# A change to a kernel

A Trainium2 kernel in raw Bass. Each change is traced through the code before it is run; then its result is given, and at the end why.

## The inputs

From the reference program:

~~~python
D_MODEL = 1024
BATCH = 1
SEQ = 512
DEPTH = 1
DEC_BATCH = 8
DEC_SEQ = 1
PAST_LEN = 2048
PAGE_SIZE = 128
HEAD_DIM = 64
N_HEADS = D_MODEL // HEAD_DIM
N_KV = 4
HPG = N_HEADS // N_KV
CMP_STRIDE = 16
CMP_BLOCK = 2 * CMP_STRIDE
CMP_HIDDEN = HEAD_DIM
SEL_BLOCK = 64
N_SELECT = 16
WINDOW = 512
Q_BLOCK = 128
S5_WIDTH = D_MODEL // 2
S5_CH = 16
S5_GROUPS = S5_WIDTH // S5_CH
S5_STATE = 64
D_FF = 4 * D_MODEL
D_Q = N_HEADS * HEAD_DIM
D_KV = N_KV * HEAD_DIM
D_IN = D_Q + 6 * D_KV + 3 * N_HEADS + S5_WIDTH + 2 * D_MODEL
SPLITS = [D_Q, D_Q + 6 * D_KV, D_Q + 6 * D_KV + 3 * N_HEADS, D_Q + 6 * D_KV + 3 * N_HEADS + S5_WIDTH]
EPS = 1e-6
NEG = -1e30
FORCE = 1e4
WIN_CACHE = min(WINDOW, PAST_LEN)
N_PAGES = PAST_LEN // PAGE_SIZE
N_PHYS = DEC_BATCH * N_PAGES + max(1, (DEC_BATCH * N_PAGES) // 4)
kernel_name = 'nsa_s5_gated_hybrid_step'
~~~

The reference program's inputs, by name, type and shape:

~~~text
x_prompt: float32 [1, 512, 1024]
x_sample: float32 [8, 1, 1024]
cache_kv_cmp: float32 [160, 128, 2, 4, 64]
cache_kv_slc: float32 [160, 128, 2, 4, 64]
state_kv_win: float32 [8, 512, 2, 4, 64]
state_s5: float32 [8, 32, 64, 2]
page_table: int32 [8, 16]
norm_mix_pre: float32 [1024]
norm_mix_post: float32 [1024]
norm_mlp_pre: float32 [1024]
norm_mlp_post: float32 [1024]
w_in: float32 [1024, 5168]
cmp_pe_k: float32 [32, 64]
cmp_w1_k: float32 [32, 64, 64]
cmp_w2_k: float32 [64, 64]
cmp_pe_v: float32 [32, 64]
cmp_w1_v: float32 [32, 64, 64]
cmp_w2_v: float32 [64, 64]
s5_a_re: float32 [32, 64]
s5_a_im: float32 [32, 64]
s5_log_dt: float32 [32]
s5_b_re: float32 [32, 64, 16]
s5_b_im: float32 [32, 64, 16]
s5_c_re: float32 [32, 16, 64]
s5_c_im: float32 [32, 16, 64]
s5_d: float32 [512]
s5_w_glu: float32 [512, 512]
s5_b_glu: float32 [512]
w_branch_nsa: float32 [1024, 1024]
w_branch_s5: float32 [512, 1024]
w_out: float32 [1024, 1024]
w_mlp_up: float32 [1024, 4096]
w_mlp_down: float32 [4096, 1024]
~~~

## The kernel

This version passes the check below. Parts that the changes do not touch are left out, as marked.

~~~python
from contextlib import ExitStack
import numpy as np
import concourse.bass as bass
from concourse import mybir
ALU = mybir.AluOpType
ACT = mybir.ActivationFunctionType
AX = mybir.AxisListType.X
F32 = mybir.dt.float32
BF16 = mybir.dt.bfloat16
I32 = mybir.dt.int32
P = 128
D = 1024
KD = D // P
T = 512
TT = T // P
NB = 8
NT = T + NB
HALF = NT // 2
PAGE = 128
N_PAGES = 16
N_PHYS = 160
NG, HPG, DH = 4, 4, 64
NH = NG * HPG
KVW = 2 * NG * DH
STRIDE = 16
NCH = N_PAGES * PAGE // STRIDE
NC = NCH - 1
NCP = T // STRIDE - 1
SELB = 64
NSEL = 33
TOPK = 16
WIN = 512
G5, N5, C5 = 32, 64, 16
NST = G5 // 2
FF = 4096
KF = FF // P
EPS = 1e-6
NEG = -1e30
FORCE = 1e4
C_KV = 1024
C_GN = C_KV + 3 * KVW
C_U = C_GN + 3 * NH
C_GM = C_U + 512
TWO_PI = 2.0 * np.pi
RND = 12582912.0
SLOT = 4096
NS = 3
CO_ID = 0
CO_MASK = CO_ID + P
CO_CMASK = CO_MASK + P
CO_ROWV = CO_CMASK + TT * NCP
CO_HSUM = CO_ROWV + TT
CO_HSUMT = CO_HSUM + 32
CO_BM = CO_HSUMT + P
CO_BMT = CO_BM + NB
CO_HM = CO_BMT + P
CO_ROW = CO_HM + NH
CO_GM16 = CO_ROW + 2
CO_PG = CO_GM16 + 4 * NB
CO_N = CO_PG + 4
# ... lines 61 to 78 left out
    j = np.arange(NSEL)
    tie = np.broadcast_to((j[None, :] < j[:, None]).astype(np.float32), (32, NSEL, NSEL)).copy()
    return c, tie
def stream_plan():
    plan = [("win", (C_U, 512), 1, 0)]
    plan += [("win", (C_KV + KVW * c, 512), 1, 0) for c in range(3)]
    plan += [("win", (C_GN, 3 * NH), 1, 0)]
    plan += [("q", (p,), 8, 0) for p in (1, 0)]
    plan += [("cmp", (NB, 0), 4, 0)]
    for b in range(NB):
        plan += [("cmp", (b, half), 0, 2) for half in range(2)]
    for q in range(4):
        plan += [("kpage", (q, bh), 8, 8) for bh in range(2)]
    plan += [("winrows", (0, bh), 4, 0) for bh in range(2)]
    for bh in range(2):
        plan += [("winrows", (1, bh), 4, 0)]
        plan += [("vpage", (q, bh), 16, 0) for q in range(4)]
    plan += [("glu", (), 1, 0)]
    plan += [("mix", (m,), 7, 0) for m in range(KD)]
    plan += [("out", (m,), 1, 0) for m in range(2)]
    plan += [("up", (m,), 1, 0) for m in range(KF // 4)]
    plan += [("down", (m,), 1, 0) for m in range(KD)]
    return plan
PLAN = stream_plan()
SLAB = {(k, a): n for n, (k, a, _, _) in enumerate(PLAN)}
def landed_counts(who):
    counts, total = [], [0] * NS
    for n, entry in enumerate(PLAN):
        total[n % NS] += 16 * entry[2 + who]
        counts.append(total[n % NS])
    return counts
LANDED = [landed_counts(0), landed_counts(1)]
def projection_units():
    u_tiles = [("gemm", ("win", (C_U, 512)), m, P, ("u", m)) for m in range(4)]
# ... lines 113 to 128 left out
HEAD_UNITS, REST_UNITS = projection_units()
N_UNITS_A = len(HEAD_UNITS) + len(REST_UNITS)
SLOT_AFTER = [i for i, unit in enumerate(REST_UNITS)
              if 5 <= i < 20 and i % 2 or unit == ("gemm", ("win", (C_GN, 3 * NH)), 0, 3 * NH, ("gn",))
              or unit[0] == "gemm" and unit[4][0] == "q"][:NST]
KV_TILES = [(c, m) for c in range(3) for m in range(4)]
def build(nc, a):
    with ExitStack() as ctx:
        def sb(name, shape, dt=F32):
            return ctx.enter_context(nc.sbuf_tensor(name, shape, dt))
        def sem(name):
            return ctx.enter_context(nc.semaphore(name))
# ... lines 141 to 144 left out
        hT = sb("hT", [P, KD, NT])
        QO = sb("QO", [P, 2 * KD * NT])
        KVU = sb("KVU", [P, 12 * NT])
        kvs = sb("kvs", [NB, 3 * KVW])
        R = sb("R", [P, 17920])
# ... lines 150 to 158 left out
        def tiny(n):
            used[0] += n
            assert used[0] <= 1696
            return small[:, used[0] - n:used[0]]
# ... lines 163 to 168 left out
        ssq, rstd = tiny(5), tiny(5)
        epsb = tiny(1)
        sqm = tiny(5 * KD).rearrange("p (t m) -> p t m", t=5)
# ... lines 172 to 184 left out
        PS = ctx.enter_context(nc.psum_tensor("PS", [P, 8, 512], F32))
# ... lines 186 to 201 left out
        yg_ready = sem("yg_ready")
        ssq_ready = sem("ssq_ready")
        root_ready = sem("root_ready")
        xn_ready = sem("xn_ready")
        xnt_full = sem("xnt_full")
        xnt_free = sem("xnt_free")
        pair_full = sem("pair_full")
        pair_free = sem("pair_free")
# ... lines 210 to 271 left out
        gain_in = sem("gain_in")
        x2_in = sem("x2_in")
        x1_ready = sem("x1_ready")
        f_ready = sem("f_ready")
        tie_in = sem("tie_in")
        od_ready = sem("od_ready")
        pcp_ready = sem("pcp_ready")
        vz_ready = sem("vz_ready")
# ... lines 280 to 288 left out
        BBT = R[:, 0:4096].rearrange("p (r i c) -> p r i c", r=2, i=NST)
        CCT = R[:, 4096:8192].rearrange("p (r i c) -> p r i c", r=2, i=NST)
        BBP = R[:, 8192:12288].rearrange("p (r i c) -> p r i c", r=2, i=NST)
        CCP = R[:, 12288:16384].rearrange("p (r i c) -> p r i c", r=2, i=NST)
        TAB = R[:, 8192:16384].rearrange("p (s r i t) -> p s r i t", s=2, r=2, i=4)
        WK = R[:, 16384:16896]
        STO = QO[0:9, KD * NT:KD * NT + 4096].rearrange("p (i c r) -> p i c r", i=NST, r=2)
# ... lines 296 to 301 left out
        BAS = KVU[:, 4 * NT:4 * NT + 2048].rearrange("p (r i t) -> p r i t", r=2, i=NST)
        BAK = R[:, 16896:17920].rearrange("p (r i t) -> p r i t", r=2, i=NST // 2)
# ... lines 304 to 308 left out
        XT = QO[:, KD * NT:KD * NT + 4096].rearrange("p (s c) -> p s c", s=8)
        w1c = R[:, 1536:3584].rearrange("p (k s h) -> p k s h", k=2, s=8)
        w2 = R[:, 3584:3648]
        SH = R[:, 3680:4192]
        PRE = R[:, 4192:4704]
        GEL = R[:, 4704:5216]
# ... lines 315 to 317 left out
        ROWST = R[:, 9824:9824 + 6144].rearrange("p (w c) -> p w c", w=3)
        QP = R[:, 9824:10336].rearrange("p (q b c) -> p q b c", q=2, b=NB)
        SA = R[:, 11872:13921]
        SW = R[:, 13921:14434]
        SC = R[:, 14434:14563]
        IMP = R[0:32, 14564:14697]
        SSEL = R[0:32, 14700:14733]
        SELX = R[:, 14740:14773]
        GH = R[:, 14780:14828]
        CMPA = R[0:32, 14828:15917].rearrange("p (j i) -> p j i", j=NSEL)
        CMPB = R[0:32, 1536:2625].rearrange("p (j i) -> p j i", j=NSEL)
        TIE = R[0:32, 2625:3714].rearrange("p (j i) -> p j i", j=NSEL)
        PTA = R[:, 1536:4096].rearrange("p (g c) -> p g c", c=P)
        PTN = R[0:NB, 4096:4352].rearrange("p (r c) -> p r c", r=2)
        PTC = R[:, 4352:4480]
        PNB = R[:, 4480:4496].rearrange("p (r b) -> p r b", r=2)
        OD = R[:, 4496:5008].rearrange("p (x d) -> p x d", d=DH)
        OS = R[:, 5008:5136].rearrange("p (b d) -> p b d", d=DH)
        KCZ = R[:, 16672:16796].rearrange("p (q j n) -> p q j n", q=2, j=2)
        PP = R[:, 9824:11872].rearrange("p (s r c) -> p s r c", s=2, r=2)
        PTP = R[:, 11872:13920].rearrange("p (s k c) -> p s k c", s=2, k=2)
        VZ = R[:, 0:1024].rearrange("p (g h d) -> p g h d", g=NG, h=HPG)
        PTPC = [R[:, c:c + 512].rearrange("p (g c) -> p g c", g=NG) for c in (14784, 15296, 15808, 1024)]
        PCF = R[:, 5216:5216 + TT * NH * 32].rearrange("p (t h n) -> p t h n", t=TT, h=NH)
        PCP = PCF[:, :, :, 0:NCP]
# ... lines 343 to 348 left out
        x1 = QO[:, 0:5 * D].rearrange("p (t d) -> p t d", d=D)
        xn2 = QO[:, 5 * D:7 * D].rearrange("p (s d) -> p s d", s=2)
        gain = QO[:, 7 * D:8 * D]
        sqj = KVU[:, 5 * D:5 * D + 5 * P].rearrange("p (t c) -> p t c", t=5)
        fT = R[:, 0:KF * NT].rearrange("p (k t) -> p k t", t=NT)
        def slab(n):
            return stream[:, n % NS, :]
        def slab_page(arg, x, keys):
            b = 2 * (x // 4) + arg[1] if keys else 4 * arg[1] + x // 4
            return b * N_PAGES + 4 * arg[0] + x % 4
        def wait_slab(eng, n):
            if PLAN[n][2]:
                eng.wait_ge(slab_in[n % NS], LANDED[0][n])
            if PLAN[n][3]:
                eng.wait_ge(rows_in[n % NS], LANDED[1][n])
        def pair(u):
            return PS[:, 2 * (u % 2):2 * (u % 2) + 2, :]
        def halves(ap):
            return ap.rearrange("p (h t) -> p h t", h=2)
        UA = N_UNITS_A
        U_GLU = UA
        U_MIX = U_GLU + 4
        U_OUT = U_MIX + 4 * KD
        U_UP = U_OUT + 2 * KD
        U_DOWN = U_UP + KF
        CB = [NB] + list(range(NB))
        CW = [(0, NB, 0, kind) for kind in range(2)]
        CW += [(1 + b, b, half, kind) for b in range(NB) for half in range(2) for kind in range(2)]
        KR = [(q, 2 * jj + bh, p) for q in range(5) for bh in range(2) for p in range(2) for jj in range(4)]
        TASKS = [(t, p, h, r, 2 if t < 2 else 1) for t in range(TT) for p in range(2)
                 for h in range(0, HPG, 2 if t < 2 else 1) for r in range(2)]
        NTK = len(TASKS)
        R_SE, R_IMP, R_SEL, R_SA = 9, 14, 30, 73
        R_CS = [34 + 10 * t for t in range(TT)]
        R_CE = [r + 5 for r in R_CS]
        PT_BANK = (5, 6, 7, 5, 6, 7, 5, 6, 7, 5)
        V_STEPS = [(kind, bh, q) for bh in range(2) for kind, q in
                   [("own", 0), ("win", 0)] + [("page", q) for q in range(4)]]
        V_AT = {1 + 4 * i: step for i, step in enumerate(V_STEPS)}
        def softmaxes(n):
            nx = TASKS[n][4]
            return [(nx * j + x, x, j, 256 * x) for x in range(nx) for j in range(2)]
        def score_block(n, j, c0):
            t = TASKS[n][0]
            return PS[:, 2 * (n % 2) + j, c0:c0 + P * (t + 1)]
        def scale_probs(eng, n, i, x, j, c0):
            t, p, h, r, nx = TASKS[n]
            col = 3 * ((2 * p + j) * HPG + h + x) + 1 + r
            k = 4 * (n % 2) + i
            S = PP[:, n % 2, j, c0:c0 + P * (t + 1)]
            return eng.tensor_scalar(S, S, ainv[:, k:k + 1], gtm[:, t, col:col + 1], ALU.mult, ALU.mult)
        def blocks(n, ap, w):
            if TASKS[n][4] == 1:
                return ap[:, 0:w].unsqueeze(1)
            return ap.rearrange("p (x c) -> p x c", x=2)[:, :, 0:w]
        def out_block(n):
            t, p, h, r, nx = TASKS[n]
            return oT[:, 4 * p + h:4 * p + h + nx, P * t:P * t + P]
        OUT_ORDER = [("g", 0)]
# ... lines 408 to 412 left out
        def _(sp):
            sp.dma_start(consts[:, :], a["consts"]).then_inc(consts_in, 16)
            def par(dst, src):
                sp.dma_start(dst, src, allow_slow_non_contiguous=True).then_inc(par_in, 16)
# ... lines 417 to 437 left out
            def compression_weights():
                sp.wait_ge(bu_full, NST)
                for k, kv in enumerate("kv"):
                    w1 = a[f"cmp_w1_{kv}"].rearrange("(f q s) (e i) h -> f q i (s e) h", f=2, q=4, e=2)
                    pe_ = a[f"cmp_pe_{kv}"].rearrange("(f q s) (e i) -> q i f (s e)", f=2, q=4, e=2)
                    for q in range(4):
                        for f in range(2):
                            col = 64 * (f ^ k)
                            sp.dma_start(w1c[32 * q:32 * q + 32, k, :, col:col + 64], w1[f, q]).then_inc(w1_in, 16)
                            sp.dma_start(peT[32 * q:32 * q + 32, k, f], pe_[q, :, f],
                                         allow_slow_non_contiguous=True).then_inc(w1_in, 16)
                    sp.dma_start(w2[64 * k:64 * k + 64, :], a[f"cmp_w2_{kv}"]).then_inc(w1_in, 16)
            for n, (kind, arg, count, _) in enumerate(PLAN):
# ... lines 451 to 456 left out
                S = slab(n)
# ... lines 458 to 494 left out
                elif kind == "mix":
                    c0 = arg[0] * P
                    dst = S[:, 0:3 * D].rearrange("p (w k c) -> p w k c", w=3, c=P)
                    for w in range(2):
                        sp.dma_start(dst[:, w], wq[:, :, C_GM + w * D + c0:C_GM + w * D + c0 + P]).then_inc(done, 16)
                    wn = a["w_branch_nsa"].rearrange("(q j h d) c -> q j d h c", q=2, j=2, h=HPG)
                    for q in range(2):
                        for j in range(2):
                            sp.dma_start(dst[64 * j:64 * j + 64, 2, 4 * q:4 * q + 4, :],
                                         wn[q, j][:, :, c0:c0 + P]).then_inc(done, 16)
                    sp.dma_start(S[:, 3 * D:3 * D + 512].rearrange("p (k c) -> p k c", c=P),
                                 a["w_branch_s5"].rearrange("(k p) c -> p k c", p=P)[:, :, c0:c0 + P]
                                 ).then_inc(done, 16)
                elif kind == "out":
                    sp.dma_start(S.rearrange("p (k c) -> p k c", c=512),
                                 a["w_out"].rearrange("(k p) c -> p k c", p=P)[:, :, 512 * arg[0]:512 * arg[0] + 512]
                                 ).then_inc(done, 16)
                elif kind == "up":
                    sp.dma_start(S.rearrange("p (k c) -> p k c", c=512),
                                 a["w_mlp_up"].rearrange("(k p) c -> p k c", p=P)[:, :, 512 * arg[0]:512 * arg[0] + 512]
                                 ).then_inc(done, 16)
                elif kind == "down":
                    sp.dma_start(S.rearrange("p (k c) -> p k c", c=P),
                                 a["w_mlp_down"].rearrange("(k p) c -> p k c", p=P)[:, :, P * arg[0]:P * arg[0] + P]
                                 ).then_inc(done, 16)
        ROWS = [P] * TT + [NB]
        N_PAR = 8
        NORM_UNITS = [(t, half) for t in range(5) for half in range(2)]
        @block.gpsimd
        def _(pool):
            n_ch = [0]
            def link(ins):
                n_ch[0] += 1
                ins.then_inc(pool_ch, 1)
                pool.wait_ge(pool_ch, n_ch[0])
            for r, name in enumerate(("s5_b_re", "s5_b_im")):
                for g in range(2):
                    pool.dma_start(bld[64 * g:64 * g + 64, r, :, :], a[name].rearrange("(i g) n c -> g n i c", g=2)[g],
                                   allow_slow_non_contiguous=True).then_inc(bld_in, 16)
            nc.gpsimd.memset(R[:, 8192:12288], 0.0).then_inc(zero_ready, 1)
            nc.gpsimd.memset(R[:, 12288:16384], 0.0).then_inc(zero_ready, 1)
            pool.wait_ge(unit_ready, 1)
            def extend(out_r, out_i, in_r, in_i, u_r, u_i, wk):
                nc.gpsimd.tensor_tensor(out_r, in_r, u_r, ALU.mult)
                link(nc.gpsimd.tensor_tensor(wk, in_i, u_i, ALU.mult))
                link(nc.gpsimd.tensor_tensor(out_r, out_r, wk, ALU.subtract))
                nc.gpsimd.tensor_tensor(out_i, in_r, u_i, ALU.mult)
                link(nc.gpsimd.tensor_tensor(wk, in_i, u_r, ALU.mult))
                link(nc.gpsimd.tensor_tensor(out_i, out_i, wk, ALU.add))
            def square(to, of):
                (vr, vi), (xr, xi) = to, of
                nc.gpsimd.tensor_tensor(tp0, xi, xi, ALU.mult)
                link(nc.gpsimd.tensor_tensor(tp1, xr, xi, ALU.mult))
                link(nc.gpsimd.tensor_tensor(vr, xr, xr, ALU.mult))
                nc.gpsimd.tensor_tensor(vr, vr, tp0, ALU.subtract)
                link(nc.gpsimd.tensor_tensor(vi, tp1, tp1, ALU.add))
# ... lines 551 to 585 left out
            for n, (kind, arg, _, count) in enumerate(PLAN):
# ... lines 587 to 597 left out
                for x in range(1, 16, 2):
                    at = slab_page(arg, x, kind == "kpage")
                    pool.indirect_dma_start(dst[:, x, :], None, slc_rows, bass.IndirectOffsetOnAxis(
                        ap=row_kv[:, at:at + 1], axis=0)).then_inc(rows_in[n % NS], 16)
            pool.wait_ge(xt_used, len(KR))
            link(nc.gpsimd.memset(VZ, 0.0))
            for hh in range(HPG):
                nc.gpsimd.tensor_copy(VZ[32 * hh:32 * hh + 32, :, hh, :],
                                      vc[0:32, NB, :].rearrange("p (g d) -> p g d", g=NG)).then_inc(vz_ready, 1)
                pool.wait_ge(vz_ready, hh + 1)
            for n in range(NTK):
                if n == 24:
                    pool.dma_start(a["kv_win_sample"][:, 0:WIN - 1].rearrange("b t k g d -> b (t k g d)"),
                                   a["state_kv_win"][:, 1:WIN].rearrange("b t k g d -> b (t k g d)")
                                   ).then_inc(copies, 16)
                pool.wait_ge(as_rec, n + 1)
                for i, x, j, c0 in softmaxes(n):
                    if j == 0:
                        ins = scale_probs(nc.gpsimd, n, i, x, j, c0)
                ins.then_inc(as_p, 1)
            pool.wait_ge(copies, 16)
        @block.scalar
        def _(act):
            n_ch = [0]
            def link(ins):
                n_ch[0] += 1
                ins.then_inc(act_ch, 1)
                act.wait_ge(act_ch, n_ch[0])
            def root(c0, c1, rows):
                return nc.scalar.activation(ssq[0:rows, c0:c1], ssq[0:rows, c0:c1], ACT.Sqrt, scale=1.0 / D,
                                            bias=epsb[0:rows, :])
            def rms(src, junk_, ready):
                for t, r in enumerate(ROWS):
                    ready(t)
                    link(nc.scalar.activation(junk_[0:r, :], src[0:r, t, :], ACT.Square,
                                              accum_out=ssq[0:r, t:t + 1]))
                    root(t, t + 1, r).then_inc(root_ready, 1)
            act.wait_ge(eps_ready, 1)
            rms(xtm, junk, lambda t: act.wait_ge(x_in[t], 16))
# ... lines 637 to 723 left out
            def xt_evac(r, w):
                act.wait_ge(xt_full, r + 1)
                if r >= 8:
                    act.wait_ge(xt_used, r - 7)
                bank = 6 + r % 2
                nc.scalar.activation(XT[:, r % 8, 0:w], PS[:, bank, 0:w], ACT.Copy).then_inc(xt_ready, 1)
            def gelu(k, b):
                w = 4 * (NC if b < NB else NCP)
                act.wait_ge(pre_ready, k + 1)
                if k:
                    act.wait_ge(l2_full, k)
                nc.scalar.activation(GEL[:, 0:w], PRE[:, 0:w], ACT.Gelu_apprx_tanh).then_inc(gelu_ready, 1)
# ... lines 736 to 817 left out
            def out_units(base, stage, which):
                for i, (kind, m) in enumerate(OUT_ORDER):
                    u = base + i
                    if kind == "g":
                        act.wait_ge(pair_full, u + 1)
                    pr = pair(u)
                    if kind == "g":
                        ins = nc.scalar.activation(halves(stage[:, m % 2, :]), pr[:, :, 0:HALF], ACT.Copy)
                    else:
                        act.wait_ge(yg_ready, KD * which + m + 1)
                        act.wait_ge(pair_free, u)
                        for t in range(TT):
                            nc.scalar.activation(sqj[:, t, :], pr[:, 0, P * t:P * t + P], ACT.Square,
                                                 accum_out=sqm[:, t, m:m + 1])
                        ins = nc.scalar.activation(sqj[0:NB, TT, :], pr[0:NB, 1, 0:P], ACT.Square,
                                                   accum_out=sqm[0:NB, TT, m:m + 1])
                    ins.then_inc(pair_free, 1)
                act.wait_ge(ssq_ready, which + 1)
                root(0, TT, P)
                root(TT, TT + 1, NB).then_inc(root_ready, 1)
            out_units(U_OUT, zo, 0)
            rms(x1, R[:, 0:D], lambda t: act.wait_ge(x1_ready, t + 1))
            act.dma_start(gain, a["norm_mlp_post"].rearrange("(o d) -> o d", o=1).to_broadcast([P, D])
                          ).then_inc(gain_in, 16)
            for m in range(KF):
                u = U_UP + m
                act.wait_ge(pair_full, u + 1)
                nc.scalar.activation(halves(fT[:, m, :]), pair(u)[:, :, 0:HALF], ACT.Relu).then_inc(pair_free, 1)
            out_units(U_DOWN, hT, 1)
            for t in range(5):
                act.wait_ge(x1_ready, 6 + t)
                if t < TT:
                    act.dma_start(a["y_prompt"][0, P * t:P * t + P, :], x1[:, t, :]).then_inc(stores, 16)
                else:
                    act.dma_start(a["y_sample"].rearrange("b o d -> (b o) d"), x1[0:NB, TT, :]).then_inc(stores, 16)
            act.wait_ge(stores, 16 * 8)
        @block.vector
        def _(dve):
            n_ch = [0]
            def link(ins):
                n_ch[0] += 1
                ins.then_inc(dve_ch, 1)
                dve.wait_ge(dve_ch, n_ch[0])
            V = nc.vector
            V.memset(epsb, EPS).then_inc(eps_ready, 1)
            dve.wait_ge(consts_in, 16)
            def pre_norm(first, src, dst, gains, roots, make=None):
                def evac(t):
                    for half in range(2):
                        v = first + 2 * t + half
                        w = ROWS[t]
                        dve.wait_ge(xnt_full, v + 1)
                        V.tensor_tensor(hT[:, 4 * half:4 * half + 4, P * t:P * t + w],
                                        PS[:, 4 + v % 4, 0:4 * w].rearrange("p (k c) -> p k c", k=4),
                                        gains[:, 4 * half:4 * half + 4].unsqueeze(2).to_broadcast([P, 4, w]),
                                        ALU.mult).then_inc(xnt_free, 1)
                if make:
                    make(0)
                for t, r in enumerate(ROWS):
                    if make and t + 1 < len(ROWS):
                        make(t + 1)
                    dve.wait_ge(root_ready, roots + t + 1)
                    link(V.reciprocal(rstd[0:r, t:t + 1], ssq[0:r, t:t + 1]))
                    if t >= 2:
                        dve.wait_ge(xnt_full, first + 2 * (t - 1))
                    V.tensor_scalar(dst[0:r, t % 2, :], src[0:r, t, :], rstd[0:r, t:t + 1], None,
                                    ALU.mult).then_inc(xn_ready, 1)
                    if t:
                        evac(t - 1)
                evac(4)
# ... lines 888 to 925 left out
            CR, CI = (x.unsqueeze(2).to_broadcast([P, NST, C5]) for x in (cor, coi))
# ... lines 927 to 939 left out
            def y_evac(q):
                dve.wait_ge(y_full, q + 1)
                V.scalar_tensor_tensor(uT[:, q, 0:T], uT[:, q, 0:T], s5d[:, q:q + 1], PS[:, 6, 0:T],
                                       ALU.mult, ALU.add)
                V.scalar_tensor_tensor(uT[:, q, T:NT], uT[:, q, T:NT], s5d[:, q:q + 1], PS[:, 7, 0:NB],
                                       ALU.mult, ALU.add).then_inc(y_free, 1)
# ... lines 946 to 948 left out
            AR, AI, NI = (x.unsqueeze(2).to_broadcast([P, NST, NB]) for x in (abr, abi, nabi))
# ... lines 950 to 1076 left out
            def selected(q):
                dve.wait_ge(s_full, q + 1)
                link(V.tensor_tensor(SA[:, 512 * q:512 * q + 512].rearrange("p (j t) -> p j t", t=SELB),
                                     PS[:, q, :].rearrange("p (j t) -> p j t", t=SELB),
                                     SELX[:, 8 * q:8 * q + 8].unsqueeze(2).to_broadcast([P, 8, SELB]), ALU.add))
                link(V.reduce_max(pmx[:, q:q + 1], SA[:, 512 * q:512 * q + 512 + (q == 3)], AX))
# ... lines 1083 to 1141 left out
            for n in range(NTK + 2):
                if n < NTK:
# ... lines 1144 to 1146 left out
                    S = PS[:, bank:bank + 2, :]
                    if nx == 2:
                        S = S.rearrange("p j (x c) -> p (j x) c", x=2)
                    D_ = S[:, :, P * t:P * t + P]
# ... lines 1151 to 1191 left out
            for m in range(KD):
                dve.wait_ge(pair_free, U_MIX + 4 * m + 4)
                A, B, N_, S_ = (mxb[:, m % 2, w, :] for w in range(4))
# ... lines 1195 to 1197 left out
            def post_norm(which, base, roots):
                dve.wait_ge(gain_in, 16 * (which + 1))
                for i, (kind, m) in enumerate(OUT_ORDER):
                    if kind == "t":
                        dve.wait_ge(pair_full, base + i + 1)
                        pr, c = pair(base + i), slice(P * m, P * m + P)
                        V.tensor_tensor(ytm[0:NB, TT, c], pr[0:NB, 1, 0:P], gain[0:NB, c], ALU.mult)
                        V.tensor_tensor(ytm[:, 0:TT, c], pr[:, 0, :].rearrange("p (t c) -> p t c", t=TT),
                                        gain[:, c].unsqueeze(1).to_broadcast([P, TT, P]),
                                        ALU.mult).then_inc(yg_ready, 1)
                dve.wait_ge(pair_free, base + len(OUT_ORDER))
                V.tensor_reduce(ssq[:, 0:TT], sqm[:, 0:TT, :], AX, ALU.add)
                V.tensor_reduce(ssq[0:NB, TT:5], sqm[0:NB, TT:5, :], AX, ALU.add).then_inc(ssq_ready, 1)
                dve.wait_ge(root_ready, roots + 1)
                V.reciprocal(rstd[:, 0:TT], ssq[:, 0:TT])
                link(V.reciprocal(rstd[0:NB, TT:5], ssq[0:NB, TT:5]))
                def add(t):
                    r = ROWS[t]
                    V.scalar_tensor_tensor(x1[0:r, t, :], ytm[0:r, t, :], rstd[0:r, t:t + 1], x1[0:r, t, :],
                                           ALU.mult, ALU.add).then_inc(x1_ready, 1)
                return add
            add = post_norm(0, U_OUT, 5)
            dve.wait_ge(x2_in, 32)
            pre_norm(10, x1, xn2, gT[:, 1, :], 6, add)
            for m in range(KF):
                dve.wait_ge(pair_free, U_UP + m + 1)
                V.tensor_tensor(fT[:, m, :], fT[:, m, :], fT[:, m, :], ALU.mult).then_inc(f_ready, 1)
            add = post_norm(1, U_DOWN, 11)
            for t in range(5):
                add(t)
        @block.tensor
        def _(pe):
            M = nc.tensor.matmul
            def tp(out, in_, rows=P):
                return nc.tensor.transpose(out, in_, ident[0:rows, 0:rows])
            def norm_transposes(first, src):
                for v0, (t, half) in enumerate(NORM_UNITS):
                    v = first + v0
                    r = ROWS[t]
                    pe.wait_ge(xn_ready, first // 2 + t + 1)
                    if v >= 4:
                        pe.wait_ge(xnt_free, v - 3)
                    for k in range(4):
                        ins = tp(PS[:, 4 + v % 4, r * k:r * k + r],
                                 src[0:r, t % 2, P * (4 * half + k):P * (4 * half + k) + P], r)
                    ins.then_inc(xnt_full, 1)
            def open_pair(u):
                if u >= 2:
                    pe.wait_ge(pair_free, u - 1)
            def gemm(u, lhs, rhs, w=P):
                n = len(lhs)
                for hf in range(2):
                    for k in range(n):
                        ins = M(pair(u)[0:w, hf, 0:HALF], lhs[k], rhs[k][:, HALF * hf:HALF * hf + HALF],
                                start=(k == 0), stop=(k == n - 1))
                return ins
            def back(u, src, w=P):
                for t in range(TT):
                    tp(pair(u)[:, 0, w * t:w * t + w], src[0:w, P * t:P * t + P], w)
                return tp(pair(u)[0:NB, 1, 0:w], src[0:w, T:NT], w)
# ... lines 1258 to 1264 left out
            def projection(u, unit):
# ... lines 1266 to 1268 left out
                if kind == "gemm":
# ... lines 1270 to 1273 left out
                    S = slab(n)[:, 0:KD * width].rearrange("p (k c) -> p k c", c=width)
# ... lines 1275 to 1383 left out
            def layer2(k):
                n = NC if CB[k] < NB else NCP
                pe.wait_ge(gelu_ready, k + 1)
                M(PS[0:64, 2 * (k % 2), 0:4 * n], w2[0:64, :], GEL[0:64, 0:4 * n], start=True, stop=True)
                for g in range(4):
                    ins = M(PS[0:n, 2 * (k % 2) + 1, 64 * g:64 * g + 64], GEL[64:128, n * g:n * g + n], w2[64:128, :],
                            start=True, stop=True)
                ins.then_inc(l2_full, 1)
# ... lines 1392 to 1408 left out
            def key_t(r):
# ... lines 1410 to 1414 left out
                S = slab(n).rearrange("p (b g c) -> p b g c", b=4, g=4)
# ... lines 1416 to 1423 left out
            def key_s(r0):
                pe.wait_ge(xt_ready, r0 + 4)
                if r0 == 64:
                    pe.wait_ge(sc_max, 1)
                for r in range(r0, r0 + 4):
                    q, b, p = KR[r]
                    jj, bh = b // 2, b % 2
                    M(PS[32 * jj:32 * jj + 32, q, :], QP[:, p, b, :], XT[:, r % 8, :],
                      start=(bh == 0 and p == 0), stop=(bh == 1 and p == 1)).then_inc(xt_used, 1)
                if r0 % 16 == 12:
                    pe.wait_ge(xt_used, r0 + 4)
                    pe.sem_inc(s_full, 1)
# ... lines 1436 to 1460 left out
            def scores(n):
                t, p, h, r, nx = TASKS[n]
                if n >= 2:
                    pe.wait_ge(as_exp, n - 1)
                for i, x, j, c0 in softmaxes(n):
                    ins = M(score_block(n, j, c0), qT[64 * j:64 * j + 64, 4 * p + h + x, P * t:P * t + P],
                            kT[64 * j:64 * j + 64, 2 * r + p, 0:P * (t + 1)], start=True, stop=True)
                ins.then_inc(as_full, 1)
# ... lines 1469 to 1520 left out
            def rows_of(b):
                return PS[32 * (b % 4):32 * (b % 4) + NH, 4, 256 * (b // 4):256 * (b // 4) + 256]
            def decode_values(kind, bh, q):
# ... lines 1524 to 1535 left out
                S = slab(n).rearrange("p (b g c) -> p b g c", b=4, g=4)
# ... lines 1537 to 1568 left out
            S = slab(n)[:, 0:2048].rearrange("p (k c) -> p k c", k=4)
# ... lines 1570 to 1579 left out
            for m in range(KD):
                n = SLAB[("mix", (m,))]
                wait_slab(pe, n)
                S = slab(n)[:, 0:3 * D].rearrange("p (w k c) -> p w k c", w=3, c=P)
# ... lines 1584 to 1598 left out
            def out_units(base, key, kt, per, src, stage):
                for i, (kind, m) in enumerate(OUT_ORDER):
                    u = base + i
                    open_pair(u)
                    if kind == "g":
                        n = SLAB[(key, (m // per,))]
                        wait_slab(pe, n)
                        S = slab(n).rearrange("p (k c) -> p k c", k=kt)
                        c = P * (m % per)
                        ins = gemm(u, [S[:, k, c:c + P] for k in range(kt)], [src[:, k, :] for k in range(kt)])
                        ins.then_inc(pair_full, 1)
                        if m % per == per - 1:
                            pe.wait_ge(pair_full, u + 1)
                            pe.sem_inc(slab_used, 1)
                    else:
                        back(u, stage[:, m % 2, :]).then_inc(pair_full, 1)
            pe.wait_ge(mix_ready, KD)
            out_units(U_OUT, "out", KD, 4, mT, zo)
            norm_transposes(10, xn2)
            pe.wait_ge(xnt_free, 20)
            for m in range(KF):
                u = U_UP + m
                open_pair(u)
                n = SLAB[("up", (m // 4,))]
                wait_slab(pe, n)
                S = slab(n).rearrange("p (k c) -> p k c", k=KD)
                c = P * (m % 4)
                ins = gemm(u, [S[:, k, c:c + P] for k in range(KD)], [hT[:, k, :] for k in range(KD)])
                ins.then_inc(pair_full, 1)
                if m % 4 == 3:
                    pe.wait_ge(pair_full, u + 1)
                    pe.sem_inc(slab_used, 1)
            pe.wait_ge(f_ready, KF)
            out_units(U_DOWN, "down", KF, 1, fT, hT)
INPUTS = ["x_prompt", "x_sample", "cache_kv_cmp", "cache_kv_slc", "state_kv_win", "state_s5", "page_table",
          "norm_mix_pre", "norm_mix_post", "norm_mlp_pre", "norm_mlp_post", "w_in",
          "cmp_pe_k", "cmp_w1_k", "cmp_w2_k", "cmp_pe_v", "cmp_w1_v", "cmp_w2_v",
          "s5_a_re", "s5_a_im", "s5_log_dt", "s5_b_re", "s5_b_im", "s5_c_re", "s5_c_im", "s5_d", "s5_w_glu",
          "s5_b_glu", "w_branch_nsa", "w_branch_s5", "w_out", "w_mlp_up", "w_mlp_down"]
KVS = (2, NG, DH)
OUTPUTS = [("y_prompt", (1, T, D)), ("y_sample", (NB, 1, D)),
# ... lines 1640 to 1643 left out
def kernel(**inputs):
# ... lines 1645 to 1651 left out
    for name, v in given.items():
        arrays[f"in_{name}"] = v
        aps[name] = nc.dram_tensor(f"in_{name}", v.shape, mybir.dt.from_np(v.dtype), kind="ExternalInput").ap()
    for name, shape in OUTPUTS:
        aps[name] = nc.dram_tensor(f"out_{name}", shape, F32, kind="ExternalOutput").ap()
# ... lines 1657 to 1660 left out
~~~

## The check

Each version is built for the chip and then run in the instruction-level simulator with its race detector on. The run must end, and the outputs must be finite and agree with the reference within bounds. A version can fail by a data race, a semaphore race, a deadlock, NaN or inf, wrong values, a read of memory that it has not written, or a refusal by the build. The simulator fills memory that was never written with NaN and refuses most reads of bytes that still belong to an earlier tile.

## Change 1, to the kernel above

~~~diff
--- before.py
+++ after.py
@@ -79,6 +79,8 @@
     j = np.arange(NSEL)
     tie = np.broadcast_to((j[None, :] < j[:, None]).astype(np.float32), (32, NSEL, NSEL)).copy()
     return c, tie
+MLP_SEQ = [("up", 0), ("up", 1), ("down", 0), ("up", 2), ("down", 1), ("up", 3), ("down", 2), ("down", 3)]
+MLP = [(kind, c, x) for kind, c in MLP_SEQ for x in range(4)]
 def stream_plan():
     plan = [("win", (C_U, 512), 1, 0)]
     plan += [("win", (C_KV + KVW * c, 512), 1, 0) for c in range(3)]
@@ -96,8 +98,7 @@
     plan += [("glu", (), 1, 0)]
     plan += [("mix", (m,), 7, 0) for m in range(KD)]
     plan += [("out", (m,), 1, 0) for m in range(2)]
-    plan += [("up", (m,), 1, 0) for m in range(KF // 4)]
-    plan += [("down", (m,), 1, 0) for m in range(KD)]
+    plan += [(kind, (c, h), 1, 0) for kind, c in MLP_SEQ for h in range(2)]
     return plan
 PLAN = stream_plan()
 SLAB = {(k, a): n for n, (k, a, _, _) in enumerate(PLAN)}
@@ -273,6 +274,16 @@
         x2_in = sem("x2_in")
         x1_ready = sem("x1_ready")
         f_ready = sem("f_ready")
+        th_ready = sem("th_ready")
+        tf_ready = sem("tf_ready")
+        ws_ready = sem("ws_ready")
+        pr_full = sem("pr_full")
+        pr_copied = sem("pr_copied")
+        pr_added = sem("pr_added")
+        mid_ready = sem("mid_ready")
+        sum_ready = sem("sum_ready")
+        yt_full = sem("yt_full")
+        yt_sq = sem("yt_sq")
         tie_in = sem("tie_in")
         od_ready = sem("od_ready")
         pcp_ready = sem("pcp_ready")
@@ -350,7 +361,38 @@
         xn2 = QO[:, 5 * D:7 * D].rearrange("p (s d) -> p s d", s=2)
         gain = QO[:, 7 * D:8 * D]
         sqj = KVU[:, 5 * D:5 * D + 5 * P].rearrange("p (t c) -> p t c", t=5)
-        fT = R[:, 0:KF * NT].rearrange("p (k t) -> p k t", t=NT)
+        F = R[:, 0:2 * KD * NT].rearrange("p (s k t) -> p s k t", s=2, k=KD)
+        TF = R[:, 8320:11440].rearrange("p (i k t) -> p i k t", i=3, k=4)
+        TH = R[:, 11440:14560].rearrange("p (i k t) -> p i k t", i=3, k=4)
+        WS = [x.rearrange("p (i k c) -> p i k c", i=4, k=4) for x in (R[:, 14560:16608], QO[:, 5 * D:7 * D])]
+        CX = [[R[:, c:c + HALF] for c in (16608, 16868, 17128, 17388)],
+              [KVU[:, c:c + HALF] for c in (4160, 4420, 4680, 5760)]]
+        yacc = KVU[:, 0:KD * NT].rearrange("p (k t) -> p k t", t=NT)
+        ytp = R[:, 0:TT * D].rearrange("p (t d) -> p t d", d=D)
+        yts = R[0:NB, 11440:11440 + D]
+        def mlp_blocks(w):
+            kind, c, x = MLP[w]
+            dst = F[:, c % 2] if kind == "up" else yacc
+            lo, hi = slice(0, HALF), slice(HALF, NT)
+            return dst[:, 2 * x, lo], dst[:, 2 * x, hi], dst[:, 2 * x + 1, lo], dst[:, 2 * x + 1, hi]
+        YT_AFTER = {29: (0, 1), 30: (2, 3), 31: (4, 5, 6, 7)}
+        BANK_USES = []
+        for w_ in range(len(MLP)):
+            BANK_USES += [("p", w_, i) for i in range(1, 8)]
+            BANK_USES += [(half, m, 0) for m in YT_AFTER.get(w_, ()) for half in "ts"]
+        BANK_AT = {use: i for i, use in enumerate(BANK_USES)}
+        def bank_of(*use):
+            return PS[:, BANK_AT[use] % 8, :]
+        def product_of(w, i):
+            return bank_of("p", w, i)[:, 0:HALF]
+        def mlp_weights(w):
+            kind, c, x = MLP[w]
+            n = SLAB[(kind, (c, x // 2))]
+            S = slab(n).rearrange("p (k c) -> p k c", k=KD)
+            c0 = 2 * P * (x % 2)
+            return n, S[:, 0:4, c0:c0 + P], S[:, 4:8, c0:c0 + P], S[:, 0:4, c0 + P:c0 + 2 * P], S[:, 4:8, c0 + P:c0 + 2 * P]
+        def adds_up(w):
+            return MLP[w][0] == "down" and MLP[w][1] > 0
         def slab(n):
             return stream[:, n % NS, :]
         def slab_page(arg, x, keys):
@@ -511,12 +553,12 @@
                                  ).then_inc(done, 16)
                 elif kind == "up":
                     sp.dma_start(S.rearrange("p (k c) -> p k c", c=512),
-                                 a["w_mlp_up"].rearrange("(k p) c -> p k c", p=P)[:, :, 512 * arg[0]:512 * arg[0] + 512]
-                                 ).then_inc(done, 16)
+                                 a["w_mlp_up"].rearrange("(k p) c -> p k c", p=P)
+                                 [:, :, D * arg[0] + 512 * arg[1]:D * arg[0] + 512 * arg[1] + 512]).then_inc(done, 16)
                 elif kind == "down":
-                    sp.dma_start(S.rearrange("p (k c) -> p k c", c=P),
-                                 a["w_mlp_down"].rearrange("(k p) c -> p k c", p=P)[:, :, P * arg[0]:P * arg[0] + P]
-                                 ).then_inc(done, 16)
+                    sp.dma_start(S.rearrange("p (k c) -> p k c", c=512),
+                                 a["w_mlp_down"].rearrange("(k p) c -> p k c", p=P)
+                                 [:, KD * arg[0]:KD * arg[0] + KD, 512 * arg[1]:512 * arg[1] + 512]).then_inc(done, 16)
         ROWS = [P] * TT + [NB]
         N_PAR = 8
         NORM_UNITS = [(t, half) for t in range(5) for half in range(2)]
@@ -616,6 +658,26 @@
                         ins = scale_probs(nc.gpsimd, n, i, x, j, c0)
                 ins.then_inc(as_p, 1)
             pool.wait_ge(copies, 16)
+            G = nc.gpsimd.tensor_tensor
+            for w in range(len(MLP)):
+                q1, p5, u2, u3 = CX[w % 2]
+                C11, C12, C21, C22 = mlp_blocks(w)
+                pool.wait_ge(pr_copied, 2 * w + 2)
+                if not adds_up(w):
+                    pool.wait_ge(pr_added, 5 * w + 1)
+                    G(C12, u2, p5, ALU.add).then_inc(mid_ready, 1)
+                    pool.wait_ge(pr_added, 5 * w + 3)
+                    G(C22, u3, p5, ALU.add).then_inc(sum_ready, 1)
+                    continue
+                pool.wait_ge(pr_added, 5 * w - 5)
+                G(C11, C11, q1, ALU.add)
+                G(C22, C22, p5, ALU.add)
+                pool.wait_ge(pr_added, 5 * w + 1)
+                link(G(C12, C12, p5, ALU.add))
+                G(C12, C12, u2, ALU.add).then_inc(mid_ready, 1)
+                pool.wait_ge(pr_added, 5 * w + 3)
+                G(C22, C22, u3, ALU.add)
+                G(C21, C21, u3, ALU.add).then_inc(sum_ready, 1)
         @block.scalar
         def _(act):
             n_ch = [0]
@@ -839,11 +901,24 @@
             rms(x1, R[:, 0:D], lambda t: act.wait_ge(x1_ready, t + 1))
             act.dma_start(gain, a["norm_mlp_post"].rearrange("(o d) -> o d", o=1).to_broadcast([P, D])
                           ).then_inc(gain_in, 16)
-            for m in range(KF):
-                u = U_UP + m
-                act.wait_ge(pair_full, u + 1)
-                nc.scalar.activation(halves(fT[:, m, :]), pair(u)[:, :, 0:HALF], ACT.Relu).then_inc(pair_free, 1)
-            out_units(U_DOWN, hT, 1)
+            for w in range(len(MLP)):
+                q1, p5 = CX[w % 2][0:2]
+                if w >= 2:
+                    act.wait_ge(pr_added, 5 * (w - 1))
+                    act.wait_ge(sum_ready, w - 1)
+                for i, to in ((1, q1), (2, p5)):
+                    act.wait_ge(pr_full, 7 * w + i)
+                    nc.scalar.activation(to, product_of(w, i), ACT.Copy).then_inc(pr_copied, 1)
+                for m in YT_AFTER.get(w, ()):
+                    act.wait_ge(yg_ready, KD + m + 1)
+                    for t in range(TT):
+                        nc.scalar.activation(sqj[:, t, :], bank_of("t", m, 0)[:, P * t:P * t + P], ACT.Square,
+                                             accum_out=sqm[:, t, m:m + 1])
+                    nc.scalar.activation(sqj[0:NB, TT, :], bank_of("s", m, 0)[0:NB, 0:P], ACT.Square,
+                                         accum_out=sqm[0:NB, TT, m:m + 1]).then_inc(yt_sq, 1)
+            act.wait_ge(ssq_ready, 2)
+            root(0, TT, P)
+            root(TT, TT + 1, NB).then_inc(root_ready, 1)
             for t in range(5):
                 act.wait_ge(x1_ready, 6 + t)
                 if t < TT:
@@ -1216,15 +1291,92 @@
                     V.scalar_tensor_tensor(x1[0:r, t, :], ytm[0:r, t, :], rstd[0:r, t:t + 1], x1[0:r, t, :],
                                            ALU.mult, ALU.add).then_inc(x1_ready, 1)
                 return add
+            def weight_sum(w, i):
+                n, A11, A12, A21, A22 = mlp_weights(w)
+                S1, S2, S3, S4 = (WS[w % 2][:, j] for j in range(4))
+                if i == 0:
+                    wait_slab(dve, n)
+                    if w >= 2:
+                        dve.wait_ge(pr_full, 7 * (w - 2) + 5)
+                    link(V.tensor_tensor(S1, A21, A22, ALU.add))
+                elif i == 1:
+                    link(V.tensor_tensor(S2, S1, A11, ALU.subtract))
+                elif i == 2:
+                    V.tensor_tensor(S3, A11, A21, ALU.subtract)
+                else:
+                    V.tensor_tensor(S4, A12, S2, ALU.subtract).then_inc(ws_ready, 1)
+            def token_sums(B, to):
+                B11, B12, B21, B22 = B[:, 0:4, 0:HALF], B[:, 0:4, HALF:NT], B[:, 4:8, 0:HALF], B[:, 4:8, HALF:NT]
+                link(V.tensor_tensor(to[:, 0], B12, B11, ALU.subtract))
+                link(V.tensor_tensor(to[:, 1], B22, to[:, 0], ALU.subtract))
+                V.tensor_tensor(B12, B22, B12, ALU.subtract)
+                return V.tensor_tensor(to[:, 2], B21, to[:, 1], ALU.subtract)
+            for i in range(4):
+                weight_sum(0, i)
             add = post_norm(0, U_OUT, 5)
             dve.wait_ge(x2_in, 32)
             pre_norm(10, x1, xn2, gT[:, 1, :], 6, add)
-            for m in range(KF):
-                dve.wait_ge(pair_free, U_UP + m + 1)
-                V.tensor_tensor(fT[:, m, :], fT[:, m, :], fT[:, m, :], ALU.mult).then_inc(f_ready, 1)
-            add = post_norm(1, U_DOWN, 11)
-            for t in range(5):
-                add(t)
+            dve.wait_ge(xnt_free, 20)
+            token_sums(hT, TH).then_inc(th_ready, 1)
+            def yt_gain(m):
+                dve.wait_ge(yt_full, m + 1)
+                c = slice(P * m, P * m + P)
+                V.tensor_tensor(yts[:, c], bank_of("s", m, 0)[0:NB, 0:P], gain[0:NB, c], ALU.mult)
+                V.tensor_tensor(ytp[:, :, c], bank_of("t", m, 0).rearrange("p (t c) -> p t c", t=TT),
+                                gain[:, c].unsqueeze(1).to_broadcast([P, TT, P]), ALU.mult).then_inc(yg_ready, 1)
+            for w, (kind, c, x) in enumerate(MLP):
+                q1, p5, u2, u3 = CX[w % 2]
+                C11, C12, C21, C22 = mlp_blocks(w)
+                more = w + 1 < len(MLP)
+                def add_product(i, to, other):
+                    dve.wait_ge(pr_full, 7 * w + i)
+                    V.tensor_tensor(to, product_of(w, i), other, ALU.add).then_inc(pr_added, 1)
+                if w >= 2:
+                    dve.wait_ge(sum_ready, w - 1)
+                dve.wait_ge(pr_copied, 2 * w + 1)
+                add_product(3, u2, q1)
+                if more:
+                    weight_sum(w + 1, 0)
+                    weight_sum(w + 1, 1)
+                dve.wait_ge(mid_ready, w + 1)
+                add_product(4, C12, C12)
+                dve.wait_ge(pr_added, 5 * w + 1)
+                add_product(5, u3, u2)
+                if more:
+                    weight_sum(w + 1, 2)
+                    weight_sum(w + 1, 3)
+                add_product(6, C11, C11 if adds_up(w) else q1)
+                if adds_up(w):
+                    dve.wait_ge(sum_ready, w + 1)
+                else:
+                    dve.wait_ge(pr_added, 5 * w + 3)
+                add_product(7, C21, C21 if adds_up(w) else u3)
+                dve.wait_ge(pr_added, 5 * w + 5)
+                dve.wait_ge(sum_ready, w + 1)
+                if kind == "up":
+                    f = F[:, c % 2, 2 * x:2 * x + 2, :]
+                    V.scalar_tensor_tensor(f, f, 0.0, f, ALU.max, ALU.mult).then_inc(f_ready, 1)
+                    dve.wait_ge(f_ready, 4 * c + x + 1)
+                if (kind, c, x) == ("up", 0, 3):
+                    token_sums(F[:, 0], TF).then_inc(tf_ready, 1)
+                if (kind, x) == ("down", 3) and c < 2:
+                    token_sums(F[:, (c + 1) % 2], TF).then_inc(tf_ready, 1)
+                if (kind, c, x) == ("up", 3, 3):
+                    token_sums(F[:, 1], TH).then_inc(tf_ready, 1)
+                if w == 29:
+                    dve.wait_ge(gain_in, 32)
+                for m in YT_AFTER.get(w, ()):
+                    yt_gain(m)
+            dve.wait_ge(yt_sq, KD)
+            V.tensor_reduce(ssq[:, 0:TT], sqm[:, 0:TT, :], AX, ALU.add)
+            V.tensor_reduce(ssq[0:NB, TT:5], sqm[0:NB, TT:5, :], AX, ALU.add).then_inc(ssq_ready, 1)
+            dve.wait_ge(root_ready, 12)
+            V.reciprocal(rstd[:, 0:TT], ssq[:, 0:TT])
+            link(V.reciprocal(rstd[0:NB, TT:5], ssq[0:NB, TT:5]))
+            for t, r in enumerate(ROWS):
+                y = ytp[:, t, :] if t < TT else yts
+                V.scalar_tensor_tensor(x1[0:r, t, :], y, rstd[0:r, t:t + 1], x1[0:r, t, :],
+                                       ALU.mult, ALU.add).then_inc(x1_ready, 1)
         @block.tensor
         def _(pe):
             M = nc.tensor.matmul
@@ -1616,20 +1768,61 @@
             out_units(U_OUT, "out", KD, 4, mT, zo)
             norm_transposes(10, xn2)
             pe.wait_ge(xnt_free, 20)
-            for m in range(KF):
-                u = U_UP + m
-                open_pair(u)
-                n = SLAB[("up", (m // 4,))]
+            pe.wait_ge(pair_free, U_OUT + 2 * KD)
+            def wait_bank(*use):
+                at = BANK_AT[use] - 8
+                if at < 0:
+                    return
+                what, w, i = BANK_USES[at]
+                if what == "p" and i <= 2:
+                    pe.wait_ge(pr_copied, 2 * w + i)
+                elif what == "p":
+                    pe.wait_ge(pr_added, 5 * w + i - 2)
+                else:
+                    pe.wait_ge(yt_sq, w + 1)
+                    pe.wait_ge(yg_ready, KD + w + 1)
+            def product(w, i, lhs, rhs):
+                wait_bank("p", w, i)
+                for k in range(4):
+                    ins = M(product_of(w, i), lhs[:, k, :], rhs[:, k, :], start=(k == 0), stop=(k == 3))
+                ins.then_inc(pr_full, 1)
+            def yt_back(m):
+                wait_bank("t", m, 0)
+                wait_bank("s", m, 0)
+                for t in range(TT):
+                    tp(bank_of("t", m, 0)[:, P * t:P * t + P], yacc[:, m, P * t:P * t + P])
+                tp(bank_of("s", m, 0)[0:NB, 0:P], yacc[:, m, T:NT]).then_inc(yt_full, 1)
+            for w, (kind, c, x) in enumerate(MLP):
+                n, A11, A12, A21, A22 = mlp_weights(w)
+                S1, S2, S3, S4 = (WS[w % 2][:, j] for j in range(4))
+                if kind == "up":
+                    B, TB = hT, TH
+                else:
+                    B, TB = F[:, c % 2], TH if c == 3 else TF
+                    if x == 0:
+                        pe.wait_ge(f_ready, 4 * c + 4)
                 wait_slab(pe, n)
-                S = slab(n).rearrange("p (k c) -> p k c", k=KD)
-                c = P * (m % 4)
-                ins = gemm(u, [S[:, k, c:c + P] for k in range(KD)], [hT[:, k, :] for k in range(KD)])
-                ins.then_inc(pair_full, 1)
-                if m % 4 == 3:
-                    pe.wait_ge(pair_full, u + 1)
+                product(w, 1, A11, B[:, 0:4, 0:HALF])
+                pe.wait_ge(ws_ready, w + 1)
+                if w == 0:
+                    pe.wait_ge(th_ready, 1)
+                if kind == "down" and x == 0:
+                    pe.wait_ge(tf_ready, c + 1)
+                product(w, 2, S1, TB[:, 0])
+                product(w, 3, S2, TB[:, 1])
+                product(w, 4, S4, B[:, 4:8, HALF:NT])
+                product(w, 5, S3, B[:, 0:4, HALF:NT])
+                product(w, 6, A12, B[:, 4:8, 0:HALF])
+                product(w, 7, A22, TB[:, 2])
+                if x % 2 == 1:
+                    pe.wait_ge(pr_full, 7 * w + 7)
                     pe.sem_inc(slab_used, 1)
-            pe.wait_ge(f_ready, KF)
-            out_units(U_DOWN, "down", KF, 1, fT, hT)
+                if w in YT_AFTER:
+                    for m in YT_AFTER[w]:
+                        if m % 2 == 0:
+                            pe.wait_ge(pr_added, 5 * (28 + m // 2) + 5)
+                            pe.wait_ge(sum_ready, 28 + m // 2 + 1)
+                        yt_back(m)
 INPUTS = ["x_prompt", "x_sample", "cache_kv_cmp", "cache_kv_slc", "state_kv_win", "state_s5", "page_table",
           "norm_mix_pre", "norm_mix_post", "norm_mlp_pre", "norm_mlp_post", "w_in",
           "cmp_pe_k", "cmp_w1_k", "cmp_w2_k", "cmp_pe_v", "cmp_w1_v", "cmp_w2_v",
~~~

### Trace

1. The diff, hunk by hunk.
 - `MLP_SEQ`/`MLP`: 8 chunk phases, 32 units `w`. Up0 is w 0-3, up1 4-7, down0 8-11, up2 12-15, down1 16-19, up3 20-23, down2 24-27, down3 28-31.
 - `stream_plan`: 16 slabs keyed `(kind, (c, h))`, one DMA each.
 - Ten new semaphores.
 - Layout: `F`, `TF`, `TH`, `WS`, `CX`, `yacc`, `ytp`, `yts`, and the bank rotation `BANK_USES` over 8 PSUM banks.
 - SP: up and down slabs, both [P, 8, 512].
 - Pool: block sums. ACT: copies of products 1 and 2, squares, roots.
 - DVE: weight sums, token sums, product adds, output gains.
 - PE: seven half-size products per unit, then `yt_back`.

2. Is the algebra right? Let the A blocks be the weights and the B blocks the tokens. The sums are S1=A21+A22, S2=S1-A11, S3=A11-A21, S4=A12-S2, T1=B12-B11, T2=B22-T1, T3=B22-B12 (written in place over B12), and T4=B21-T2. The products are A11·B11, S1·T1, S2·T2, S4·B22, S3·T3, A12·B21 and A22·T4. Then u2=P1+P3, u3=u2+P5, C11=P1+P6, C12=u2+P2+P4, C21=u3+P7, C22=u3+P2. This is Winograd's form with the sign of T4 folded in, so it is correct. `ALU.max, ALU.mult` of f gives relu(f)·f, the squared relu.

3. Do the counts agree? `pr_full` gains 7 per unit, `pr_copied` 2, `pr_added` 5. At w=0 the Pool waits `pr_added` 1 (u2 written) and 3 (u3 written). At w=16 it waits `pr_added` 75, so units 0-14 are done, which covers w=8, the last writer of the same yacc blocks. `f_ready` runs 4c+x+1 in phase order, up to 16. `tf_ready` is raised after w=3, 11, 19 and 23, and down c waits c+1. All of these match.

4. Do the Pool chains hold? In an accumulating unit `link(G(C12, C12, p5, ALU.add))` stands before the second C12 add and after the first C22 add, so both later adds follow a completed wait. Each Q7 core also keeps to its own partitions. The DVE reads C11 after `mid_ready`, raised by a later Pool instruction than the C11 add. No Pool operand lies in PSUM.

5. Is a PSUM bank reused too early? At w=0 the products take banks 0-6, and w=1 product 1 takes bank 7. Earlier users are closed by `pe.wait_ge(xnt_free, 20)` and `pe.wait_ge(pair_free, U_OUT + 2 * KD)`. A middle trip: w=1 product 2 is use 8, bank 0, and waits `pr_copied` 1. After w=29 come t0, s0, t1, s1, so w=30 product 1 replaces w=29 product 4 and waits `pr_added` 147, while product 5 replaces t0 and waits `yt_sq` and `yg_ready`. At the end t4 replaces s3, s4 replaces w=31 product 1, and s7 replaces product 7. Each wait names the true last reader.

6. Can the engines wait in a circle near the end? PE issues `yt_back(0)` after w=29 on `pr_added` 145 and `sum_ready` 29, both from w=28. The DVE reaches `yt_gain(0)` after the w=29 adds, and ACT after the w=29 copies. Before m=6 PE waits `pr_added` 160, which the DVE reaches before `yt_gain(4)`. No cycle appears.

7. Are the weight sums safe? WS[1] lies over `xn2`, first written for unit 1 inside w=0, after the transposes that `xnt_full` closed. A set is rewritten after `pr_full` 7(w-2)+5, product 5 being its last reader. A slab is released after `pr_full` 7w+7, and PE has already waited `ws_ready` w+1, so the DVE's slab reads are over. WS[0] at R 14560-16608 is written before `post_norm(0)`. The places of `mT`, `zo`, `ytm` and `mxb` are in lines left out, so that overlap is not judged.

8. The layout of R, in columns: F[:,0] 0-4160, F[:,1] 4160-8320, TF 8320-11440, TH 11440-14560, WS[0] to 16608, CX[0] to 17648, within 17920. In KVU yacc ends at 4160, CX[1] uses 4160-4940 and 5760-6020, and `sqj` sits at 5120-5760. The live sets do not collide here.

9. What do the output buffers alias? `ytp` is R 0-4096, inside F[:,0]. Its last PE reader is down2, w=27. The first `yt_gain` follows w=29, so it is free. `yts = R[0:NB, 11440:11440 + D]` is R 11440-12464 on partitions 0-7. TH[:,0] is 4·260=1040 columns, 11440-12480. So `yts` lies wholly inside TH[:,0]. Is TH dead by then?

10. Who reads TH late? At w=23 the DVE runs `token_sums(F[:, 1], TH)`, filling TH with the sums for down3. PE then has `B, TB = F[:, c % 2], TH if c == 3 else TF`, so for c=3, w=28 to 31, TB is TH. `product(w, 2, S1, TB[:, 0])` reads TH[:,0] on all 128 partitions at w=28, 29, 30 and 31. TH is live until w=31 ends; TF is the one that is dead after w=27.

11. When is `yts` written? `YT_AFTER` is {29: (0,1), 30: (2,3), 31: (4..7)}. At the end of w=29 the DVE runs `V.tensor_tensor(yts[:, c], bank_of("s", m, 0)[0:NB, 0:P], gain[0:NB, c], ALU.mult)` for m=0, over columns 11440-11568 of partitions 0-7. That overwrites part of T1 before two units that need it.

12. Does a wait order that write against w=30 product 2? The DVE waits `yt_full` 1, raised after PE's w=29 work, so reads at w=28 and 29 are behind it. PE's w=30 product 2 waits `ws_ready` 31, raised in the middle of the DVE's w=29 trip before `yt_gain`. For its bank it replaces w=29 product 5 and waits `pr_added` 148, also before `yt_gain`. Nothing makes the DVE wait for `pr_full` 212 (w=30 product 2) before writing, and nothing makes PE wait for `yg_ready` 9 before reading. The two engines are independent streams joined only by semaphores, as the Trainium skill's architecture overview says, so write and read are unordered.

13. The same pair recurs: m=2,3 write `yts` after w=30 with w=31 product 2 unordered against them. For m=0,1 the order at w=31 is fixed, and fixed wrongly: product 2 waits `pr_added` 153 through its bank's former user (w=30 product 5), which comes after `yt_gain(0)`. So w=31 reads gained outputs as T1 on partitions 0-7, spoiling C12 and C22 of output tiles 6 and 7. Wrong values would follow even if no race were reported.

14. Weighing. The bank rotation, counts, Pool chains and algebra close. The fault is `yts` over the live TH[:,0]. The unordered pair at w=29/30 comes first and exists whatever the timing; the certain wrong values at w=31 come later and would only be seen in the final comparison. The race detector should report the DVE write of `yts` against the PE read of `TB[:, 0]`. The forecast is a data race.

Verdict before the run: it fails with a data race (chance of passing: 3 in 100).

### Result

The version failed with a data race.

~~~text
RaceCondition: Single-core race (core 0)
WRITE(R) without proper synchronization with prior op READ(R) which is PE instruction #4113, but this WRITE is only synchronized with PE instructions through #4103.
Prior Instruction I-13500 :  PE Matmult wait:S[pr_added]>=148 out=[dt.float32@PS_set+3584:[[4096, 128], [1, 260]]] in=[dt.float32@R_set+11440:[[17920, 128], [1, 260]], dt.float32@R_set+14560:[[17920, 128], [1, 128]]] start_tensor_calc=True stop_tensor_calc=False tile_size=(128, 128) tile_position=(0, 0) 
Current Instruction I-8079 : DVE TensorTensor wait:S[yt_full]>=1 out=[dt.float32@R_set+11440:[[17920, 8], [1, 128]]] in=[dt.float32@PS_set+1536:[[4096, 8], [1, 128]], dt.float32@QO_set+7168:[[8320, 8], [1, 128]]] op=AluOpType.mult 
~~~

## Trying a fix

Steps 9 to 12 found it: the DVE write I-8079 is `yt_gain(0)` into `yts` at R 11440, and the PE read I-13500, waiting `pr_added` 148, is w=30 product 2 reading `TH[:, 0]`. `yts` needs dead columns; TF's last readers end at w=27.

~~~diff
--- before.py
+++ after.py
@@ -370,5 +370,5 @@
         yacc = KVU[:, 0:KD * NT].rearrange("p (k t) -> p k t", t=NT)
         ytp = R[:, 0:TT * D].rearrange("p (t d) -> p t d", d=D)
-        yts = R[0:NB, 11440:11440 + D]
+        yts = R[0:NB, 8320:8320 + D]
         def mlp_blocks(w):
             kind, c, x = MLP[w]
~~~

Columns 8320 to 9344 lie inside TF, past F and `ytp`. TF is last filled after w=19 and last read by w=27 product 7, whose `pr_full` 196 the DVE has waited for before w=29. Down3 reads TH and F[:,1], both left intact. No count changes. The remaining risk is a late fault that the first one hid, in the bank handovers of w=30 and 31 or the final comparison; recounting the handovers found none. Chance of passing: 93 in 100.

The patched version failed with a data race.

~~~text
RaceCondition: Single-core race (core 0)
WRITE(KVU) without proper synchronization with prior op WRITE(KVU) which is Activation instruction #607, but this WRITE is only synchronized with Activation instructions through #606.
Prior Instruction I-5539 : ACT Activation wait:S[yg_ready]>=9 out=[dt.float32@KVU_set+5120:[[6240, 128], [1, 128]], dt.float32@small_set+475:[[1696, 128], [1, 1]]] in=[dt.float32@PS_set+1024:[[4096, 128], [1, 128]], 0, 1, 0] func=ActivationFunctionType.Square 
Current Instruction I-5545 : ACT Activation wait:S[yg_ready]>=10 out=[dt.float32@KVU_set+5120:[[6240, 128], [1, 128]], dt.float32@small_set+476:[[1696, 128], [1, 1]]] in=[dt.float32@PS_set+2048:[[4096, 128], [1, 128]], 0, 1, 0] func=ActivationFunctionType.Square 
~~~

### A second try, on top of the first

The first fault is gone: `yts` in TF passed, and a fault it hid now shows. Both instructions are ACT squares writing KVU 5120, `sqj[:, 0, :]`. I-5539 (#607) is m=0, t=0, with the accumulator output at column 475 and a wait on `yg_ready` 9. I-5545 is m=1, t=0, column 476, waiting `yg_ready` 10. ACT is synchronized with itself only through #606, so no wait covers the m=0 squares before m=1 reuses the scratch. The old `out_units` had `act.wait_ge(pair_free, u)` there, which included the previous unit's squares; the change's new loop dropped it. The repair must make ACT wait for its own m earlier sets. `yt_sq` counts exactly one per set, on the last square. The same wait serves m=2 to 7.

~~~diff
--- before.py
+++ after.py
@@ -912,4 +912,6 @@
                 for m in YT_AFTER.get(w, ()):
                     act.wait_ge(yg_ready, KD + m + 1)
+                    if m:
+                        act.wait_ge(yt_sq, m)
                     for t in range(TT):
                         nc.scalar.activation(sqj[:, t, :], bank_of("t", m, 0)[:, P * t:P * t + P], ACT.Square,
~~~

Before set m the count m needs sets 0 to m-1, all issued earlier on ACT, so the wait closes every reuse of `sqj`, sample rows included, and cannot form a circle. No count changes, and the waits of PE and DVE on `yt_sq` stay valid. On the DVE, `yts` and `ytp` columns are distinct, and the last sums follow `yt_sq` 8. What remains is a hidden fault in the tail or values out of bounds. Chance of passing: 91 in 100.

The patched version passed the check.

The passing run confirms both patches: `yts` in TF, and ACT waiting for its earlier squares. It does not show what a chip does, since the patched version was not run on one. The first patch removes the overlap of `yts` with TH. The second orders writes of scratch that no printed line reads, so by the printed lines it satisfies the check and changes no output. Neither takes back any part of the change. The new wait adds nothing at m=2 and m=4: there `yg_ready` already follows a `yt_sq` wait of PE, in product 7 of w=30 and of w=31. At m=1, 3, 5, 6 and 7 the printed lines give no other such wait.

## Why change 1 failed

Two rules decide the case. Engines run in parallel and are ordered only by semaphores, as the Trainium skill's architecture overview says, so a buffer may be reused on another engine only after a wait that covers its last reader. Before the change neither TH nor `yts` existed. The check also asks for a completed wait or an explicit drain between two ACT writes to the same bytes, as the second message shows for `sqj`. This is not a rule for every engine: the matmuls that accumulate into one bank have no such wait, and the passing run accepts them.

A chip would be harmed by the first fault: w=31's product 2 follows `yt_gain(0)` in every timing, so it takes gained outputs as token sums (from the code; not run). The second touches scratch that no printed line reads.

The trace in hindsight. Steps 9 to 12 decided the first fault, and the first message confirms their pair. Recounted: product 2 of w=30 is use 215, replacing use 207, product 5 of w=29; w=31's product 2 is use 226, replacing 218, product 5 of w=30. The trace did not ask what orders ACT's writes of `sqj` from one tile to the next. The run after the first try shows that this gap alone fails the check once `yts` is moved; it was hidden because the first race stopped the earlier run. Step 13's certain damage at w=31 follows from the code but was not run; the patched version lacks that overlap. Step 7 left `mT`, `zo`, `ytm` and `mxb` to left-out lines; the passing run reports no fault there.

To carry over. When a change reuses dead scratch for an output buffer and emits that output before the last units finish, list each operand buffer's last reader by unit number, including conditional choices such as `TH if c == 3 else TF`, and check that the first write waits for it. When it replaces a loop, list the waits of the old loop and find what each one ordered, the engine's own scratch included.
